# A change to a kernel

A Trainium2 kernel in raw Bass for eight cores. Each change is traced through the code before it is run; then its result is given, and at the end why.

## The inputs

From the reference program:

~~~python
D_MODEL = 1024
BATCH = 1
SEQ = 512
DEPTH = 2
DEC_BATCH = 1
DEC_SEQ = 64
PAST_LEN = 512
CHUNK = 64
N_A_LAYERS = DEPTH // 2
N_B_LAYERS = DEPTH - N_A_LAYERS
MLSTM_HEADS = 8
MLSTM_QK_DIM = D_MODEL // (2 * MLSTM_HEADS)
MLSTM_V_DIM = D_MODEL // MLSTM_HEADS
MLSTM_IN_WIDTH = 2 * MLSTM_HEADS * MLSTM_QK_DIM + MLSTM_HEADS * MLSTM_V_DIM + D_MODEL + 2 * MLSTM_HEADS
GATE_SOFTCAP = 15.0
SB_HEADS = 8
SB_HEAD_DIM = D_MODEL // SB_HEADS
SB_QUERY_BLOCK = 128
D_FF = 2816
CONV_WIDTH = 3
NORM_EPS = 1e-6
NEG_BIG = -1e30
kernel_name = "yoco_mlstm_stickbreaking_convffn_step"
_drawn_inputs = setup_inputs
def setup_inputs(seed: int = 0) -> dict:
    key = jax.random.key(seed)
    ks = jax.random.split(key, 24)
    f32 = jnp.float32
    D = D_MODEL
    def nrm(k, shape, scale):
        return jax.random.normal(k, shape, f32) * scale
    b_gates = jnp.concatenate([nrm(ks[10], (N_A_LAYERS, MLSTM_HEADS), 0.1),
                               3.0 + nrm(ks[11], (N_A_LAYERS, MLSTM_HEADS), 0.1)], axis=-1)
    return {
        'x_prompt': nrm(ks[0], (BATCH, SEQ, D), 1.0),
        'x_sample': nrm(ks[1], (DEC_BATCH, DEC_SEQ, D), 1.0),
        'cache_k': nrm(ks[2], (DEC_BATCH, PAST_LEN, SB_HEADS, SB_HEAD_DIM), 1.0),
        'cache_v': nrm(ks[3], (DEC_BATCH, PAST_LEN, SB_HEADS, SB_HEAD_DIM), 1.0),
        'state_mlstm_c': nrm(ks[4], (N_A_LAYERS, DEC_BATCH, MLSTM_HEADS, MLSTM_QK_DIM, MLSTM_V_DIM), 0.1),
        'state_mlstm_n': nrm(ks[5], (N_A_LAYERS, DEC_BATCH, MLSTM_HEADS, MLSTM_QK_DIM), 0.1),
        'state_mlstm_m': nrm(ks[6], (N_A_LAYERS, DEC_BATCH, MLSTM_HEADS), 0.5),
        'state_ffn_conv': nrm(ks[7], (DEPTH, DEC_BATCH, CONV_WIDTH - 1, D_FF), 1.0),
        'g_mix_norm': 1.0 + nrm(ks[8], (DEPTH, D), 0.02),
        'w_mlstm_in': nrm(ks[9], (N_A_LAYERS, D, MLSTM_IN_WIDTH), D ** -0.5),
        'b_mlstm_gates': b_gates,
        'g_mlstm_out': 1.0 + nrm(ks[12], (N_A_LAYERS, D), 0.02),
        'w_mlstm_out': nrm(ks[13], (N_A_LAYERS, D, D), D ** -0.5),
        'g_kv_norm': 1.0 + nrm(ks[14], (D,), 0.02),
        'w_kv': nrm(ks[15], (D, 2 * D), D ** -0.5),
        'w_sb_q': nrm(ks[16], (N_B_LAYERS, D, D), D ** -0.5),
        'w_sb_o': nrm(ks[17], (N_B_LAYERS, D, D), D ** -0.5),
        'g_ffn_norm': 1.0 + nrm(ks[18], (DEPTH, D), 0.02),
        'w_ffn_up': nrm(ks[19], (DEPTH, D, 2 * D_FF), D ** -0.5),
        'w_ffn_conv': nrm(ks[20], (DEPTH, CONV_WIDTH, D_FF), CONV_WIDTH ** -0.5),
        'b_ffn_conv': nrm(ks[21], (DEPTH, D_FF), 0.02),
        'w_ffn_down': nrm(ks[22], (DEPTH, D_FF, D), D_FF ** -0.5),
        'g_final': 1.0 + nrm(ks[23], (D,), 0.02),
    }
def setup_inputs(seed=0):
    import zlib
    import numpy as np
    out = dict(_drawn_inputs(seed))
    spreads = {}
    factors = {'state_mlstm_n': 64.0,
     'state_mlstm_m': 3.321,
     'g_mlstm_out': 4.769,
     'g_kv_norm': 8.239,
     'b_ffn_conv': 4.036,
     'g_final': 24.25,
     'cache_k': 10.779,
     'g_ffn_norm': 2.749}
    for name, (base, spread) in spreads.items():
        noise = np.random.default_rng([zlib.crc32(name.encode()), seed]).standard_normal(out[name].shape)
        drawn = base * np.exp(spread * noise) if base else spread * noise
        out[name] = __import__('jax').numpy.asarray(drawn.astype(out[name].dtype))
    for name, factor in factors.items():
        out[name] = (out[name] * factor).astype(out[name].dtype)
    return out
~~~

## The kernel

This version passes the check below. Parts that the changes do not touch are left out, as marked.

~~~python
import numpy as np
import concourse.bass as bass
import concourse.mybir as mybir
from contextlib import ExitStack
P = 128
D, KT = 1024, 8
NT, OLD = 512, 384
W = 128
TS, PAST = 64, 512
HEAD = 62
OWN = 65
SHARE = W - TS
H, PAIRS, DK, DV, DH = 8, 4, 64, 128, 128
DA = DV + 1
FF, FT = 2816, 22
# ... lines 16 to 20 left out
GROUPS, GH = 2, 4
# ... lines 22 to 24 left out
LAST = OLD
EXT = OLD + NT
RUNS = (("A", LAST), ("B", 0)) + tuple(("A", w) for w in WINDOWS) + (("A", LAST), ("B", 1))
FAST_RUNS = 2
C_MIXA, C_OUT, C_FFNA, C_KV, C_MIXB, C_FFNB = 0, 8, 16, 24, 32, 40
# ... lines 30 to 32 left out
OFF_K, OFF_V, OFF_Q, OFF_O, OFF_OUT = 0, 4, 12, 16, 24
OFF_FFN = 32
FG, LAG = FT // 2, 2
# ... lines 36 to 51 left out
OFF_VB, OFF_OB, OFF_FFNB = 0, 8, 16
NB = OFF_FFNB + len(FFN_BLOCKS)
NRAW, NSP = 14, 4
BANKS = 8
STAT_LAG = 2
# ... lines 57 to 71 left out
def ka_at(r):
    return OFF_KA + (H if paired(r) else 0)
# ... lines 74 to 79 left out
def plan():
    block, first, use, where, turns, release, fill = 0, {}, {}, [], [0] * BANKS, [], {}
    inside, nxt, held = 0, 0, ()
    for r, (kind, ws) in enumerate(RUNS):
        first[r] = block
        def new(*name, full=True):
            nonlocal nxt
            while nxt % BANKS in held:
                nxt += 1
            bank = nxt % BANKS
            assert (r,) + name not in use
            use[(r,) + name] = len(where)
            where.append((bank, turns[bank]))
            turns[bank] += 1
            nxt += 1
            if full:
                filled(*name)
            return bank
        def filled(*name):
            fill[use[(r,) + name]] = len(fill) + 1
        def ends(*name):
            release.append((True, use[(r,) + name]))
        def goes_on(n=1):
            nonlocal inside
            for _ in range(n):
                inside += 1
                release.append((False, inside))
        def four(*name):
            new(*name, full=False), goes_on(3), filled(*name), ends(*name)
# ... lines 109 to 127 stand in the diff
                goes_on(), filled("y", 0), goes_on(), new("yT", 0)
            else:
                goes_on(2), filled("y", 0)
            goes_on(), filled("y", 1), ends("y", 1)
            held = ()
        if kind == "A":
# ... lines 134 to 157 left out
            for j in range(len(NUM_HEADS)):
                new("num", j)
            four("o", 1)
            if r == 0:
# ... lines 162 to 171 stand in the diff
                new("ms", 2)
                four("qb", 1)
            else:
                new("yT", 1), new("ms", 2)
# ... lines 176 to 179 left out
        else:
# ... lines 181 to 183 left out
            for gs in (((0,), (1,)) if ws else ((0, 1),)):
# ... lines 185 to 189 left out
                if not ws:
                    four("va", 1)
                for g in gs:
                    for k in tiles:
# ... lines 194 to 203 stand in the diff
    first[len(RUNS)] = block
    return first, use, where, release, fill
# ... lines 206 to 216 stand in the diff
def split_order():
    out = {}
    for r in range(len(RUNS)):
        for o in range(FIRST[r + 1] - FIRST[r]):
# ... lines 221 to 223 left out
SPLIT = split_order()
# ... lines 225 to 227 left out
        self.stat, self.squares = {}, {}
# ... lines 229 to 233 left out
NORMS = Norms()
A_NO = {r: n for n, r in enumerate(r for r, (kind, _) in enumerate(RUNS) if kind == "A")}
B_NO = {r: n for n, r in enumerate(r for r, (kind, _) in enumerate(RUNS) if kind == "B")}
# ... lines 237 to 241 left out
class Steps:
    def __init__(self, eng, sem):
        self.eng, self.sem, self.n = eng, sem, 0
# ... lines 245 to 250 left out
    def wait(self, count):
        self.eng.wait_ge(self.sem, count)
def build(nc, A, O):
    ctx = ExitStack()
    with ctx:
        def sb(name, shape, dt=F32, scope=ctx):
            return scope.enter_context(nc.sbuf_tensor(name, shape, dt))
        def sem(name):
            return ctx.enter_context(nc.semaphore(name))
        wraw = sb("wraw", [P, NRAW, D])
        whi, wlo = sb("whi", [P, NSP, D], F32R), sb("wlo", [P, NSP, D], F32R)
        ident = sb("ident", [P, P])
# ... lines 263 to 266 left out
        out_half = sb("out_half", [P, KT])
# ... lines 268 to 291 left out
        sb("rest3", [P, 3 * KT * G_ROWS - H * DK], scope=mix)
        gcol = sb("gcol", [P, 6, H], scope=mix)
        hstat = sb("hstat", [P, 4, H], scope=mix)
# ... lines 295 to 304 stand in the diff
        sq0 = sb("sq0", [P, NSQ0, NT], scope=load)
        load.close()
        ktok = sb("ktok", [P, 4, H * DK], scope=load)
# ... lines 308 to 319 left out
        kwo = sb("kwo", [P, 3, H * DK], scope=gates)
        gates.close()
        load.close()
# ... lines 323 to 329 stand in the diff
        qb = sb("qb", [P, H, W], scope=att)
# ... lines 331 to 337 stand in the diff
        xf = sb("xf", [P, KT, 2, W], F32R, tail)
        tok, ytok = sb("tok", [P, 2, 512], scope=tail), sb("ytok", [P, D], scope=tail)
        acc, gel = sb("acc", [P, 2, 2, W], scope=tail), sb("gel", [P, 2, 2, W], scope=tail)
# ... lines 341 to 348 left out
        banks = ctx.enter_context(nc.psum_tensor("banks", [P, BANKS, 512], F32))
# ... lines 350 to 352 left out
        w_loaded = [sem(f"w_loaded{s}") for s in range(NRAW)]
        w_high, w_split, w_used = sem("w_high"), sem("w_split"), sem("w_used")
        out_full = sem("out_full")
        out_free = [sem(f"out_free{s}") for s in range(BANKS)]
        dve_done, act_done, pool_done = sem("dve_done"), sem("act_done"), sem("pool_done")
        consts_ready, psum_clear, warm_ready = sem("consts_ready"), sem("psum_clear"), sem("warm_ready")
        gain_loaded, half_loaded, half_high, w_halves = sem("gain_loaded"), sem("half_loaded"), sem("half_high"), sem("w_halves")
        par_loaded, win_loaded, gates_loaded = sem("par_loaded"), sem("win_loaded"), sem("gates_loaded")
        x_loaded = [sem(f"x_loaded{j}") for j in range(KT // 2)]
        x_first = sem("x_first")
        sq0_ready, sq0_used = sem("sq0_ready"), sem("sq0_used")
        gate_stored, dec_loaded, wb_loaded, dec_masked = sem("gate_stored"), sem("dec_loaded"), sem("wb_loaded"), sem("dec_masked")
        sq_ready, sq_used, rstd_raw = sem("sq_ready"), sem("sq_used"), sem("rstd_raw")
        x_high, x_split, rstd_ready = sem("x_high"), sem("x_split"), sem("rstd_ready")
        xq_ready, xk_high, xk_ready = sem("xq_ready"), sem("xk_high"), sem("xk_ready")
        xf_high, xf_ready, prev_ready = sem("xf_high"), sem("xf_ready"), sem("prev_ready")
        g_high, g_split = sem("g_high"), sem("g_split")
        gate_act, gate_dve = sem("gate_act"), sem("gate_dve")
# ... lines 371 to 377 stand in the diff
        spilled, spill_loaded = sem("spilled"), sem("spill_loaded")
        zc_ready, zc_log, sp_ready = sem("zc_ready"), sem("zc_log"), sem("sp_ready")
        prob_ready = sem("prob_ready")
        flag_ready, y_stat, y_raw, y_root = sem("flag_ready"), sem("y_stat"), sem("y_raw"), sem("y_root")
        y_ready = sem("y_ready")
        y_squared = sem("y_squared")
        y_stored, k_stored, tail_stored = sem("y_stored"), sem("k_stored"), sem("tail_stored")
        gbias_scaled, small_loaded, masks_loaded = sem("gbias_scaled"), sem("small_loaded"), sem("masks_loaded")
        q_cleared, gfin_loaded = sem("q_cleared"), sem("gfin_loaded")
        def fb(ap):
            return ap.bitcast(F32)
        def bank(u):
            return banks[:, WHERE[u][0], :]
        def full(eng, u):
            eng.wait_ge(out_full, FILL[u])
        def freed(ins, u):
            ins.then_inc(out_free[WHERE[u][0]], 1)
        def copied(eng, u):
            eng.wait_ge(out_free[WHERE[u][0]], WHERE[u][1] + 1)
        def multiplied(eng, b):
            ends, n = RELEASE[b]
# ... lines 399 to 402 left out
        def by_heads(ap, h=GH):
            return ap.rearrange("p (h q) -> p h q", h=h)
# ... lines 405 to 445 left out
        def _(dma):
            def load_blocks(r, start, end):
                for o in range(start, end):
# ... lines 449 to 453 left out
                    src, n = block_src(r, o)
                    dma.dma_start(wraw[:, b % NRAW, 0:n], src).then_inc(w_loaded[b % NRAW], 16)
            def run(r):
                kind, ws = RUNS[r]
                if kind == "A":
# ... lines 459 to 465 left out
                    def x_pair(j):
                        src = A["x_now"][j] if ws == LAST else A["x"][2 * j:2 * j + 2, :, ws:ws + NT].rearrange("k p t -> p k t")
# ... lines 468 to 496 left out
        def _(pe):
            mm = nc.tensor.matmul
            tr = nc.tensor.transpose
            def take(u):
                at, turn = WHERE[u]
                if turn:
                    pe.wait_ge(out_free[at], turn)
                return bank(u)
            def ready(b):
                if b in SPLIT:
                    pe.wait_ge(w_split, SPLIT[b] + 1)
# ... lines 508 to 512 left out
            def stats(r, k, first, end, column=False):
                s = NORMS.squares[r, k]
                out = bank(USE[r, "ms", k]) if first else take(USE[r, "ms", k])
                for m in range(first, end):
                    pe.wait_ge(sq_ready, KT * s + m + 1)
                    if column:
                        ins = mm(out[:, 0:1], sq[:, m % NSQ, :], mean_d[:, 0:1], start=(m == 0), stop=(m == KT - 1))
# ... lines 520 to 530 stand in the diff
                for t in range(tiles):
                    ins = tr(out[:, t * H:(t + 1) * H], rstd[0:H, t * P:(t + 1) * P], ident[0:H, 0:H])
                ins.then_inc(out_full, 1)
            def window_block(b, out, src, n, first=True, last=True, k0=0, wait=None):
                ready(b)
                for k in range(n):
                    if wait is not None:
                        wait(k0 + k)
# ... lines 539 to 546 stand in the diff
                    ins = window_block(b + j, out[:, j * W:(j + 1) * W], src, KT, wait=wait if j == 0 else None)
# ... lines 548 to 554 stand in the diff
                    for kk in range(2):
                        k = 2 * g + kk
                        if wait is not None:
                            wait(k)
                        hi, lo = halves(b + g, slice(kk * 512, (kk + 1) * 512))
                        mm(out, halves_of_x(k, 0), hi, start=(k == 0), stop=False)
# ... lines 561 to 566 stand in the diff
            def ffn(r, b0, k, y, begin=None):
                base = g_base(r)
                def up(g, j, out):
# ... lines 570 to 579 left out
                    ins.then_inc(out_full if j == 3 else w_used, 1)
                def transposed(g):
# ... lines 582 to 585 left out
                    ins.then_inc(out_full, 1)
# ... lines 587 to 598 left out
                for g in range(FG):
                    out = take(USE[r, "U", g])
# ... lines 601 to 608 stand in the diff
                    if g >= LAG:
                        for f in (2 * (g - LAG), 2 * (g - LAG) + 1):
# ... lines 611 to 621 left out
                ins.then_inc(out_full, 1)
# ... lines 623 to 633 left out
            def run_a(r, ws):
                b0, n = FIRST[r], A_NO[r]
# ... lines 636 to 724 left out
                for j, heads in enumerate(NUM_HEADS):
# ... lines 726 to 732 left out
                    ins.then_inc(out_full, 1)
                own_tokens(b0 + OFF_O + 4, USE[r, "o", 1])
                if r == 0:
                    pe.wait_ge(kw_ready, 2 * n + 2)
                    for i in range(PAIRS):
                        mm(take(USE[r, "state", i])[:, 0:2 * DA], kw_own[:, i * P:(i + 1) * P],
                           vaug[:, 3, 2 * i:2 * i + 2, :].rearrange("p e d -> p (e d)"), start=True, stop=True
                           ).then_inc(out_full, 1)
                for j in range(2):
                    out = take(USE[r, "hT", j])
                    pe.wait_ge(gated, 2 * n + j + 1)
                    for c in range(4):
# ... lines 745 to 754 stand in the diff
                    out = take(USE[r, "qb", 0])
                    for half in range(2):
                        for j in range(4):
# ... lines 758 to 765 left out
                            if half:
                                ins.then_inc(out_full if j == 3 else w_used, 1)
# ... lines 768 to 774 left out
                for c in range(2):
                    by_tokens(b0 + ka_at(r) + 4 * c, USE[r, "ka", c], lambda k, e: xk[:, k, e, :],
                              wait=None if c else (lambda k: pe.wait_ge(xk_ready, KT * n + k + 1)))
# ... lines 778 to 786 left out
            def run_b(r, general):
                b0, n, tiles = FIRST[r], B_NO[r], key_tiles(general)
# ... lines 789 to 812 left out
                def sums(g):
                    pe.wait_ge(sp_ready, zbase + (g + 1) * kts)
                    for k, tile in enumerate(tiles):
# ... lines 816 to 818 left out
                        for l in range(k, kts):
                            src, first_l = sp[:, slot(g, l), :], first_query(tiles[l])
# ... lines 821 to 856 left out
                else:
# ... lines 858 to 861 left out
                    values(r, b0 + OFF_VB, (1,))
                    sums(0)
                    sums(1)
# ... lines 865 to 878 stand in the diff
            pe.wait_ge(psum_clear, 1)
# ... lines 880 to 887 left out
        def _(act):
# ... lines 889 to 891 left out
            def split_until(end):
                while split_to[0] < end:
                    s = split_to[0]
                    c = SPLIT_BLOCKS[s]
                    if s == 0:
                        split_half(1)
                        continue
                    act.wait_ge(w_loaded[c % NRAW], 16 * (c // NRAW + 1))
                    if s >= NSP:
                        multiplied(act, SPLIT_BLOCKS[s - NSP])
                    a(whi[:, s % NSP, :], wraw[:, c % NRAW, :], ACT.Copy).then_inc(w_high, 1)
                    split_to[0] += 1
# ... lines 904 to 912 left out
            def square(s, m, src):
                if m >= NSQ:
                    act.wait_ge(sq_used, 7 * s + m - NSQ + 1)
                elif s and m == 0:
                    act.wait_ge(sq_used, 7 * s)
                a(sq[:, m % NSQ, :], src, ACT.Square).then_inc(sq_ready, 1)
            def inverse_root(u, width):
                act.preload_act_table_set(LN_EXP)
                full(act, u)
                own.link(a(nr[:, 0:width], bank(u)[:, 0:width], ACT.Ln, bias=eps[:, 0:1]))
# ... lines 923 to 928 stand in the diff
                for g in range(FG + 1):
                    ahead = s0 + splits_ahead_of(g)
                    end = s0 + FFN_SPLITS
# ... lines 932 to 942 left out
                    if g < FG:
                        u = USE[r, "U", g]
                        if g == 0:
                            act.wait_ge(rstd_ready, NORMS.stat[r, 1 - layer] + 1)
# ... lines 947 to 963 left out
            def run_a(r, ws):
                b0, n = FIRST[r], A_NO[r]
                s0 = SPLIT[b0]
                stat = [None] + [NORMS.squares[r, k] for k in (1, 2)]
# ... lines 968 to 1043 left out
                for j, heads in enumerate(NUM_HEADS):
                    u = USE[r, "num", j]
                    act.wait_ge(den_ready, len(NUM_HEADS) * n + j + 1)
                    for c, h in enumerate(heads):
                        ins = a(hsq[:, h, :], bank(u)[:, c * DA:c * DA + DV], ACT.Square, accum_out=hstat[:, 1, h:h + 1])
                    ins.then_inc(hsq_ready, 1)
# ... lines 1050 to 1063 stand in the diff
                    u = USE[r, "y", c]
                    full(act, u)
                    freed(a(ytok[:, c * 512:(c + 1) * 512], bank(u), ACT.Copy), u)
                    copied(act, USE[r, "yT", c])
                    if paired(r):
                        for m in range(4 * c, 4 * c + 4):
                            a(xq[:, m, :], x[:, m, :], ACT.Copy, scale=par[:, C_MIXB + m:C_MIXB + m + 1]).then_inc(xq_ready, 1)
                for m in range(KT):
                    square(stat[2], m, x[:, m, :])
                for m in range(KT):
                    a(xk[:, m, 0, :], x[:, m, :], ACT.Copy, scale=par[:, C_KV + m:C_KV + m + 1]).then_inc(xk_high, 1)
# ... lines 1075 to 1085 left out
                    values(r, r)
            def run_b(r, general):
# ... lines 1088 to 1094 stand in the diff
                    return GH * (W - first_query(tile))
                def softplus(g):
# ... lines 1097 to 1112 left out
                        t = zc[:, slot(g, k), 0:width(tile)]
                        a(t, t, ACT.Exp).then_inc(prob_ready, 1)
# ... lines 1115 to 1121 stand in the diff
                        softplus(g)
                        weights(g)
                        attended(g)
                else:
# ... lines 1126 to 1141 stand in the diff
                n = B_NO[r]
                act.preload_act_table_set(LN_EXP)
# ... lines 1144 to 1150 left out
                a(yst[:, 3:4], yst[:, 3:4], ACT.Exp, scale=-0.5).then_inc(y_raw, 1)
# ... lines 1152 to 1154 left out
                for c in range(2):
                    cols = slice(c * 512, (c + 1) * 512)
                    a(y2[:, cols], xy[:, cols], ACT.Copy, scale=yst[:, 4:5]).then_inc(y_ready, 1)
# ... lines 1158 to 1166 left out
        def _(dve):
# ... lines 1168 to 1170 left out
            def split_until(end):
                while split_to[0] < end:
                    s = split_to[0]
                    c = SPLIT_BLOCKS[s]
                    if s == 0:
                        split_half(1)
                        continue
                    dve.wait_ge(w_high, s + 1)
                    v.tensor_tensor(wlo[:, s % NSP, :], wraw[:, c % NRAW, :], fb(whi[:, s % NSP, :]), ALU.subtract
                                    ).then_inc(w_split, 1)
                    split_to[0] += 1
            def split_half(half):
# ... lines 1183 to 1188 left out
                v.tensor_tensor(wlo[:, 0, cols], wraw[:, 0, cols], fb(whi[:, 0, cols]), ALU.subtract).then_inc(w_halves, 1)
                if half:
                    dve.wait_ge(w_halves, 2)
# ... lines 1192 to 1200 stand in the diff
                dve.wait_ge(rstd_raw, s + 1)
                full(dve, u)
# ... lines 1203 to 1207 left out
                dve.wait_ge(rstd_ready, s + 1)
            def low_of_x(r, m, gain_):
# ... lines 1210 to 1215 stand in the diff
                tap = [par[:, taps + i * FT:taps + (i + 1) * FT] for i in range(2)]
                own.link(v.tensor_tensor(prev_taps[:, layer, :, 0], old[:, :, 1], tap[1], ALU.mult))
# ... lines 1218 to 1269 left out
            def run_a(r, ws):
                b0, n = FIRST[r], A_NO[r]
                s0 = SPLIT[b0]
                stat = [NORMS.stat[r, k] for k in range(3)]
# ... lines 1274 to 1386 left out
                def gate_heads(j):
                    copied(dve, USE[r, "o", j])
                    hs = slice(4 * j, 4 * j + 4)
# ... lines 1390 to 1394 left out
                for j, heads in enumerate(NUM_HEADS):
                    u = USE[r, "num", j]
                    full(dve, u)
                    hs = slice(heads[0], heads[-1] + 1)
# ... lines 1399 to 1406 left out
                v.scalar_tensor_tensor(out=hstat[:, 2, :], in0=hstat[:, 1, :], scalar=1.0 / DV, in1=hstat[:, 2, :], op0=ALU.mult,
                                       op1=ALU.add).then_inc(hvar_ready, 1)
                dve.wait_ge(inv_ready, n + 1)
                for j, heads in enumerate(NUM_HEADS):
                    u = USE[r, "num", j]
                    hs = slice(heads[0], heads[-1] + 1)
                    freed(v.tensor_tensor(hn[:, hs, :], heads_of(u, heads)[:, :, 0:DV],
                                          hstat[:, 3, hs].unsqueeze(2).broadcast_to([P, len(heads), DV]), ALU.mult), u)
# ... lines 1415 to 1426 stand in the diff
                        full(dve, u)
                        for e in range(2):
                            part = slice(e * DK, (e + 1) * DK)
                            ins = v.scalar_tensor_tensor(out=cst[part, i, :], in0=S[part, i, :],
                                                         scalar=wb[part, 2 * i + e, W - 1:W],
                                                         in1=bank(u)[part, e * DA:(e + 1) * DA], op0=ALU.mult, op1=ALU.add)
# ... lines 1433 to 1442 stand in the diff
                    u = USE[r, "yT", c]
                    full(dve, u)
                    t = x[:, 4 * c:4 * c + 4, :]
                    freed(v.tensor_tensor(t, by_heads(bank(u)), t, ALU.add), u)
                for m in range(KT):
                    dve.wait_ge(xk_high, KT * n + m + 1)
                    v.scalar_tensor_tensor(out=xk[:, m, 1, :], in0=x[:, m, :], scalar=par[:, C_KV + m:C_KV + m + 1],
                                           in1=fb(xk[:, m, 0, :]), op0=ALU.mult, op1=ALU.subtract).then_inc(xk_ready, 1)
# ... lines 1451 to 1473 left out
                if not paired(r):
# ... lines 1475 to 1477 left out
                    v.tensor_tensor(kT[:, :, :], kT[:, :, :], kc[:, :, :], ALU.add).then_inc(cache_added, 1)
                    for c in range(2):
                        copied(dve, USE[r, "va", c])
                    v.tensor_tensor(vv[:, :], vv[:, :], vc[:, :], ALU.add).then_inc(cache_added, 1)
# ... lines 1482 to 1488 stand in the diff
                    return GH * (W - first_query(tile))
                dve.wait_ge(masks_loaded, 2 * 16)
                def masked(g):
                    if general and g:
                        full(dve, USE[r, "av", g - 1])
                    for k, tile in enumerate(tiles):
# ... lines 1495 to 1501 left out
                        dve.sem_inc(out_free[WHERE[u][0]], 1)
                def softplus(g):
                    for k, tile in enumerate(tiles):
                        dve.wait_ge(zc_log, zb + g * kts + k + 1)
                        cols = slice(0, width(tile))
                        v.scalar_tensor_tensor(out=sp[:, slot(g, k), cols], in0=zc[:, slot(g, k), cols], scalar=0.0,
                                               in1=za[:, slot(g, k), cols], op0=ALU.max, op1=ALU.add).then_inc(sp_ready, 1)
                def weights(g):
                    for k, tile in enumerate(tiles):
                        u = USE[r, "sum", g, tile]
                        full(dve, u)
                        if not general:
                            q0 = first_query(tile)
                            at = slice(q0, q0 + W - TS)
                            v.tensor_reduce(reach[0:1, g, at], by_heads(bank(u)[0:1, 0:width(tile)])[:, :, 0:W - TS].rearrange(
# ... lines 1517 to 1544 stand in the diff
            def finish(r):
                n = B_NO[r]
                first, second = USE[r, "y", 0], USE[r, "y", 1]
                dve.wait_ge(y_squared, 2 * n + 1)
                v.tensor_scalar(yst[:, 2:3], yst[:, 0:1], 1.0 / D, EPS, ALU.mult, ALU.add).then_inc(y_stat, 1)
# ... lines 1550 to 1568 left out
        def _(pool):
# ... lines 1570 to 1582 left out
            def run_a(r, ws):
                n = A_NO[r]
                pool.wait_ge(x_loaded[KT // 2 - 1], 16 * (n + 1))
                pool.dma_start(rows[:, :, :], A["rows"][:, :, ws:ws + NT]).then_inc(rows_loaded, 16)
                pool.dma_start(c0[:, :, :], A["c0"]).then_inc(rows_loaded, 16)
                g.memset(vaug[:, :, :, DV:DA], 1.0).then_inc(ones_ready, 1)
# ... lines 1589 to 1592 left out
                for j, src in enumerate((gneg[:, OLD:NT], gwold[:, :])):
                    pool.dma_start(gate_rows[j].rearrange("o (h t) -> (o h) t", h=H), src).then_inc(gate_stored, 16)
                pool.wait_ge(gate_stored, 32 * (n + 1))
                pool.dma_start(dec[:, :, :].rearrange("p h t -> p (h t)"), gate_rows[0].broadcast_to([P, H * W])
# ... lines 1597 to 1603 stand in the diff
                pool.dma_start(vc[:, :], A["cache_v"][tile]).then_inc(cache_loaded, 16)
                if r == 0:
                    copied(pool, USE[r, "state", PAIRS - 1])
# ... lines 1607 to 1617 left out
            def last_gain():
                pool.dma_start(gfin[:, :], A["g_final"].broadcast_to([P, D])).then_inc(gfin_loaded, 16)
            def run_b(r, general):
# ... lines 1621 to 1628 left out
                else:
                    copied(pool, USE[r - 1, "qb", 1])
                    last_gain()
                    for c in range(2):
# ... lines 1633 to 1639 stand in the diff
                pool.wait_ge(tail_stored, 16 * (3 + n))
# ... lines 1641 to 1647 left out
def program(nc, shapes):
    A = {name: nc.dram_tensor("in_" + name, shape, F32, kind="ExternalInput").ap() for name, shape in shapes}
# ... lines 1650 to 1653 left out
def core_masks(core):
    ends = core_ends()
    sample = core == CORES - 1
    keys, queries = np.arange(P), np.arange(W)
    out = np.full((MASKS, P, W), NEG_BIG, np.float32)
    before = keys[:, None] < queries[None, :]
# ... lines 1660 to 1680 left out
def core_rows(core):
    ends = core_ends()
# ... lines 1683 to 1705 left out
def kernel(x_prompt, x_sample, cache_k, cache_v, state_mlstm_c, state_mlstm_n, state_mlstm_m, state_ffn_conv,
# ... lines 1707 to 1717 left out
    def columns(w):
        k, n = w.shape
        return np.ascontiguousarray(w.reshape(k // P, P, n // P, P).transpose(2, 1, 0, 3).reshape(n // P, P, k))
    def wide(w):
        k, n = w.shape
        return np.ascontiguousarray(w.reshape(k // (2 * P), 2, P, n // 512, 512).transpose(3, 0, 2, 1, 4)
                                    .reshape(n // 512 * (k // (2 * P)), P, 1024))
# ... lines 1725 to 1734 left out
    gate_bias[G_LI:G_LI + H, 0], gate_bias[G_LF:G_LF + H, 0] = b_mlstm_gates[0, :H], b_mlstm_gates[0, H:]
# ... lines 1736 to 1745 stand in the diff
    maps = []
    for core in range(CORES):
        sample = core == CORES - 1
        stream = np.zeros((EXT, D), np.float32)
# ... lines 1750 to 1800 left out
~~~

## The check

Each version is built for the chip and then run in the instruction-level simulator with its race detector on. The run must end, and the outputs must be finite and agree with the reference within bounds. A version can fail by a data race, a semaphore race, a deadlock, NaN or inf, wrong values, a read of memory that it has not written, or a refusal by the build. The simulator fills memory that was never written with NaN and refuses most reads of bytes that still belong to an earlier tile.

## Change 1, to the kernel above

~~~diff
--- before.py
+++ after.py
@@ -109,19 +109,23 @@
         def values():
             for c in range(2):
                 four("va", c)
+        def projected():
+            four("proj", 0)
+            new("proj", 1, full=False), goes_on(2), new("projT", 0), goes_on(), filled("proj", 1), ends("proj", 1)
         def ffn(k):
             nonlocal held
             y = (new("y", 0, full=False), new("y", 1, full=False))
-            held = y + (where[use[r, "ms", k]][0],)
+            held = y
             for g in range(FG):
                 new("U", g, full=False)
                 goes_on()
                 if g == 0:
-                    filled("ms", k)
-                    held = y
+                    new("projT", 1), goes_on(2), new("ms", k)
                 elif g <= LAG:
-                    new("T", g - 1)
-                goes_on(2), filled("U", g), ends("U", g)
+                    new("T", g - 1), goes_on(2)
+                else:
+                    goes_on(2)
+                filled("U", g), ends("U", g)
                 if g >= LAG:
                     goes_on(), new("T", g), goes_on()
             if kind == "A":
@@ -162,10 +166,7 @@
                 for i in range(PAIRS):
                     new("state", i)
             new("hT", 0), new("hT", 1)
-            for m in range(KT):
-                new("out", m), ends("out", m)
-                if m == STAT_LAG:
-                    new("ms", 1, full=False)
+            projected()
             ffn(1)
             if paired(r):
                 new("qb", 0, full=False), new("yT", 1), goes_on(3), filled("qb", 0), ends("qb", 0)
@@ -194,10 +195,7 @@
                         new("sum", g, k)
                 for g in gs:
                     new("av", g)
-            for m in range(KT):
-                new("ob", m), ends("ob", m)
-                if m == STAT_LAG:
-                    new("ms", 0, full=False)
+            projected()
             ffn(0)
         block = len(release)
         assert block - first[r] == blocks_of(r)
@@ -206,11 +204,11 @@
 FIRST, USE, WHERE, RELEASE, FILL = plan()
 def splits(r, o):
     if RUNS[r][0] == "A":
-        if OFF_K <= o < OFF_OUT or o >= ka_at(r):
+        if OFF_K <= o < OFF_FFN or o >= ka_at(r):
             return True
         at = o - OFF_FFN
     else:
-        if o < OFF_OB:
+        if o < OFF_FFNB:
             return True
         at = o - OFF_FFNB
     return 0 <= at < len(FFN_BLOCKS) and ffn_block_splits(FFN_BLOCKS[at])
@@ -295,10 +293,11 @@
         stream = ExitStack()
         xhl = sb("xhl", [P, 4, KT, 2, W], F32R, stream)
         stream.close()
-        tg, hn, hx = (sb("tg", [P, H, W], scope=stream), sb("hn", [P, H, DV], scope=stream), sb("hx", [P, KT, W], scope=stream))
+        tg, hn = sb("tg", [P, H, W], scope=stream), sb("hn", [P, H, DV], scope=stream)
         qw, sdec = sb("qw", [P, PAIRS, 2, W], scope=stream), sb("sdec", [P, H, W], scope=stream)
         S = sb("S", [P, PAIRS, DA], scope=stream)
-        sb("rest", [P, KT * 2 * NT - 5 * H * W - PAIRS * DA], scope=stream)
+        hx = sb("hx", [P, KT, 2, W], F32R, stream)
+        sb("rest", [P, KT * 2 * NT - 6 * H * W - PAIRS * DA], scope=stream)
         hsq = sq
         load = ExitStack()
         xraw = sb("xraw", [P, KT, NT], scope=load)
@@ -323,7 +322,10 @@
         stream.close()
         mix.close()
         late = ExitStack()
-        xq = sb("xq", [P, KT, W], scope=late)
+        queries = ExitStack()
+        xq = sb("xq", [P, KT, W], scope=queries)
+        queries.close()
+        ah_lo = sb("ah_lo", [P, KT, W], F32R, late)
         kT, vv = sb("kT", [P, H, W], scope=late), sb("vv", [P, D], scope=late)
         kc, vc = sb("kc", [P, H, W], scope=late), sb("vc", [P, D], scope=late)
         att = ExitStack()
@@ -331,7 +333,7 @@
         KTS = len(key_tiles(True))
         zc, za = sb("zc", [P, KTS, GN], scope=att), sb("za", [P, KTS, GN], scope=att)
         sp = za
-        ah = sb("ah", [P, H, W], scope=att)
+        ah = sb("ah", [P, H, W], F32R, att)
         kg, vg = sb("kg", [P, EARLIER, H, W], scope=att), sb("vg", [P, EARLIER, D], scope=att)
         att.close()
         tail = ExitStack()
@@ -371,7 +373,7 @@
         rows_loaded, ones_ready = sem("rows_loaded"), sem("ones_ready")
         kw_ready, dec_shift, dec_ready, qw_ready = sem("kw_ready"), sem("dec_shift"), sem("dec_ready"), sem("qw_ready")
         den_ready, hsq_ready, hvar_ready, inv_ready = sem("den_ready"), sem("hsq_ready"), sem("hvar_ready"), sem("inv_ready")
-        tanh_ready, gated = sem("tanh_ready"), sem("gated")
+        gated, hx_high, hx_ready, ah_high = sem("gated"), sem("hx_high"), sem("hx_ready"), sem("ah_high")
         conv_ready, gelu_ready, hid_ready = sem("conv_ready"), sem("gelu_ready"), sem("hid_ready")
         f_high, f_split, rows_taken = sem("f_high"), sem("f_split"), sem("rows_taken")
         cache_loaded, cache_added = sem("cache_loaded"), sem("cache_added")
@@ -520,11 +522,6 @@
                     else:
                         ins = mm(out[:, 0:W], mean_d[:, :], sq[:, m % NSQ, :], start=(m == 0), stop=(m == KT - 1))
                     ins.then_inc(out_full if m == KT - 1 else sq_used, 1)
-            def lagging_stats(r, k, m):
-                if m >= STAT_LAG:
-                    stats(r, k, m - STAT_LAG, m - STAT_LAG + 1, True)
-            def last_stats(r, k):
-                stats(r, k, KT - STAT_LAG, KT, True)
             def roots_by_tokens(u, stat, tiles):
                 out = take(u)
                 pe.wait_ge(rstd_ready, stat + 1)
@@ -539,8 +536,6 @@
                     ins = mm(out, wraw[:, b % NRAW, k * P:(k + 1) * P], src[:, k0 + k, :],
                              start=(first and k == 0), stop=(last and k == n - 1))
                 return ins
-            def whole_block(b, u, src, wait=None):
-                window_block(b, take(u)[:, 0:W], src, KT, wait=wait).then_inc(out_full, 1)
             def four_blocks(b, u, src, wait=None, behind_first=None):
                 out = take(u)
                 for j in range(4):
@@ -548,7 +543,7 @@
                     ins.then_inc(out_full if j == 3 else w_used, 1)
                     if j == 0 and behind_first is not None:
                         behind_first()
-            def by_tokens(b, u, halves_of_x, wait=None):
+            def by_tokens(b, u, halves_of_x, wait=None, behind_second=None):
                 out = take(u)
                 for g in range(4):
                     ready(b + g)
@@ -561,6 +556,17 @@
                         mm(out, halves_of_x(k, 0), lo, start=False, stop=False)
                         ins = mm(out, halves_of_x(k, 1), hi, start=False, stop=(k == KT - 1))
                     ins.then_inc(out_full if g == 3 else w_used, 1)
+                    if g == 1 and behind_second is not None:
+                        behind_second()
+            def projected(r, b, halves_of_x, wait):
+                by_tokens(b, USE[r, "proj", 0], halves_of_x, wait)
+                by_tokens(b + 4, USE[r, "proj", 1], halves_of_x, behind_second=lambda: projection_turned(r, 0))
+            def projection_turned(r, c):
+                copied(pe, USE[r, "proj", c])
+                out = take(USE[r, "projT", c])
+                for j in range(4):
+                    ins = tr(out[:, j * W:(j + 1) * W], ytok[:, (4 * c + j) * P:(4 * c + j + 1) * P], ident[:, :])
+                ins.then_inc(out_full, 1)
             def values(r, b, parts=(0, 1)):
                 for c in parts:
                     by_tokens(b + 4 * c, USE[r, "va", c], lambda k, e: xk[:, k, e, :])
@@ -601,8 +607,10 @@
                     for j in range(4):
                         up(g, j, out)
                         if j == 0 and g == 0:
-                            last_stats(r, k)
-                        elif j == 0 and g <= LAG:
+                            projection_turned(r, 1)
+                        elif j == 2 and g == 0:
+                            stats(r, k, 0, KT, True)
+                        elif j == 0 and 0 < g <= LAG:
                             transposed(g - 1)
                         elif j == 1 and g == LAG and begin is not None:
                             begin()
@@ -745,10 +753,7 @@
                         h = 4 * j + c
                         ins = tr(out[:, c * W:(c + 1) * W], hn[:, h, :], ident[:, :])
                     ins.then_inc(out_full, 1)
-                for m in range(KT):
-                    whole_block(b0 + OFF_OUT + m, USE[r, "out", m], hx,
-                                wait=(lambda k: copied(pe, USE[r, "hT", k // 4])) if m == 0 else None)
-                    lagging_stats(r, 1, m)
+                projected(r, b0 + OFF_OUT, lambda k, e: hx[:, k, e, :], lambda k: pe.wait_ge(hx_ready, KT * n + k + 1))
                 y = [take(USE[r, "y", c]) for c in range(2)]
                 ffn(r, b0 + OFF_FFN, 1, y)
                 if paired(r):
@@ -865,14 +870,11 @@
                     values_there()
                     attend(0)
                     attend(1)
-                for m in range(KT):
-                    whole_block(b0 + OFF_OB + m, USE[r, "ob", m], ah,
-                                wait=(lambda k: copied(pe, USE[r, "av", k // GH])) if m == 0 else None)
-                    lagging_stats(r, 0, m)
+                projected(r, b0 + OFF_OB, lambda k, e: (ah_lo if e else ah)[:, k, :], lambda k: copied(pe, USE[r, "av", k // GH]))
                 y = [take(USE[r, "y", c]) for c in range(2)]
                 def x_added():
                     for m in range(KT):
-                        copied(pe, USE[r, "ob", m])
+                        copied(pe, USE[r, "projT", m // 4])
                         mm(y[m // 4][:, (m % 4) * P:(m % 4 + 1) * P], x[:, m, :], ident[:, :], start=(m % 4 == 0), stop=False)
                 ffn(r, b0 + OFF_FFNB, 0, y, x_added)
             pe.wait_ge(warm_ready, 1)
@@ -923,6 +925,20 @@
                 a(nr[:, 0:width], nr[:, 0:width], ACT.Exp, scale=-0.5).then_inc(rstd_raw, 1)
             def high_of_x(r, m, gain_):
                 a(xf[:, m, 0, :], x[:, m, :], ACT.Copy, scale=par[:, gain_ + m:gain_ + m + 1]).then_inc(xf_high, 1)
+            def residual(r, so, s1, gain_, squares):
+                split_until(so + 6)
+                for c in range(2):
+                    u = USE[r, "proj", c]
+                    if c:
+                        split_until(s1 + 3)
+                    full(act, u)
+                    freed(a(ytok[:, c * 512:(c + 1) * 512], bank(u), ACT.Copy), u)
+                    split_until(s1 + 4 if c else so + H)
+                    copied(act, USE[r, "projT", c])
+                    for m in range(4 * c, 4 * c + 4):
+                        high_of_x(r, m, gain_)
+                    for m in range(4 * c, 4 * c + 4):
+                        square(squares, m, x[:, m, :])
             def ffn(r, layer, s0, b0):
                 base = g_base(r)
                 bias = C_CONV + layer * 4 * FT + 3 * FT
@@ -1050,14 +1066,18 @@
                 act.wait_ge(hvar_ready, n + 1)
                 own.link(a(hstat[:, 2, :], hstat[:, 2, :], ACT.Ln))
                 a(hstat[:, 3, :], hstat[:, 2, :], ACT.Exp, scale=-0.5).then_inc(inv_ready, 1)
+                split_until(s0 + 26)
                 output_gate(1)
                 act.preload_act_table_set(LN_EXP)
                 s1 = SPLIT[b0 + OFF_FFN]
-                for m in range(KT):
-                    split_until(s1 + min(m + 1, NSP))
-                    copied(act, USE[r, "out", m])
-                    high_of_x(r, m, C_FFNA)
-                    square(stat[1], m, x[:, m, :])
+                so = SPLIT[b0 + OFF_OUT]
+                split_until(so + 4)
+                for j in range(2):
+                    full(act, USE[r, "hT", j])
+                    for k in range(4 * j, 4 * j + 4):
+                        a(hx[:, k, 0, :], bank(USE[r, "hT", j])[:, (k % 4) * W:(k % 4 + 1) * W], ACT.Copy, scale=out_half[:, k:k + 1]
+                          ).then_inc(hx_high, 1)
+                residual(r, so, s1, C_FFNA, stat[1])
                 inverse_root(USE[r, "ms", 1], 1)
                 ffn(r, 0, s1, b0 + OFF_FFN)
                 for c in range(2):
@@ -1088,7 +1108,8 @@
                 n, tiles = B_NO[r], key_tiles(general)
                 kts, zb = len(tiles), z_base(r)
                 act.preload_act_table_set(LN_EXP)
-                split_until(SPLIT[FIRST[r] + OFF_VB] + H)
+                so = SPLIT[FIRST[r] + OFF_OB]
+                split_until(so)
                 def slot(g, k):
                     return k if general else g * kts + k
                 def width(tile):
@@ -1115,7 +1136,7 @@
                 def attended(g):
                     u = USE[r, "av", g]
                     full(act, u)
-                    freed(a(ah[:, g * GH:(g + 1) * GH, :], by_heads(bank(u)), ACT.Copy), u)
+                    a(ah[:, g * GH:(g + 1) * GH, :], by_heads(bank(u)), ACT.Copy).then_inc(ah_high, 1)
                 if general:
                     values(r, r - 1)
                     for g in range(GROUPS):
@@ -1126,16 +1147,14 @@
                     softplus(0)
                     softplus(1)
                     values(r, r - 1)
+                    split_until(so + 2)
                     weights(0)
                     weights(1)
+                    split_until(so + 3)
                     attended(0)
                     attended(1)
                 s1 = SPLIT[FIRST[r] + OFF_FFNB]
-                for m in range(KT):
-                    split_until(s1 + min(m + 1, NSP))
-                    copied(act, USE[r, "ob", m])
-                    high_of_x(r, m, C_FFNB)
-                    square(NORMS.squares[r, 0], m, x[:, m, :])
+                residual(r, so, s1, C_FFNB, NORMS.squares[r, 0])
                 inverse_root(USE[r, "ms", 0], 1)
                 ffn(r, 1, s1, FIRST[r] + OFF_FFNB)
             def finish(r):
@@ -1192,9 +1211,6 @@
                     dve.sem_inc(w_split, 1)
             def spread_roots(h, first=0):
                 return rstd[:, first:first + W].unsqueeze(1).broadcast_to([P, h, W])
-            def add_to(u, dst):
-                full(dve, u)
-                freed(v.tensor_tensor(dst, bank(u)[:, 0:W], dst, ALU.add), u)
             def refine(s, u, width):
                 t = rstd_t[:, 0:width]
                 r_ = nr[:, 0:width]
@@ -1210,6 +1226,16 @@
                 dve.wait_ge(xf_high, KT * r + m + 1)
                 v.scalar_tensor_tensor(out=xf[:, m, 1, :], in0=x[:, m, :], scalar=par[:, gain_ + m:gain_ + m + 1],
                                        in1=fb(xf[:, m, 0, :]), op0=ALU.mult, op1=ALU.subtract).then_inc(xf_ready, 1)
+            def residual(r, so, s1, gain_):
+                split_until(so + H)
+                for c in range(2):
+                    u = USE[r, "projT", c]
+                    full(dve, u)
+                    t = x[:, 4 * c:4 * c + 4, :]
+                    freed(v.tensor_tensor(t, by_heads(bank(u)), t, ALU.add), u)
+                    for m in range(4 * c, 4 * c + 4):
+                        low_of_x(r, m, gain_)
+                    split_until(s1 + 3 + c)
             def taps_of_cache(layer):
                 taps, at = C_CONV + layer * 4 * FT, C_PREV + layer * 2 * FT
                 old = par[:, at:at + 2 * FT].rearrange("p (f i) -> p f i", i=2)
@@ -1415,12 +1441,21 @@
                 for j, heads in enumerate(NUM_HEADS):
                     copied(dve, USE[r, "num", j])
                 gate_heads(0)
+                split_until(s0 + 26)
                 gate_heads(1)
+                so = SPLIT[b0 + OFF_OUT]
+                split_until(so + 4)
                 for j in range(2):
                     u = USE[r, "hT", j]
-                    full(dve, u)
-                    freed(v.tensor_tensor(hx[:, 4 * j:4 * j + 4, :], by_heads(bank(u)),
-                                          out_half[:, 4 * j:4 * j + 4].unsqueeze(2).broadcast_to([P, 4, W]), ALU.mult), u)
+                    dve.wait_ge(hx_high, KT * n + 4 * j + 4)
+                    for k in range(4 * j, 4 * j + 4):
+                        ins = v.scalar_tensor_tensor(out=hx[:, k, 1, :], in0=bank(u)[:, (k % 4) * W:(k % 4 + 1) * W],
+                                                     scalar=out_half[:, k:k + 1], in1=fb(hx[:, k, 0, :]), op0=ALU.mult,
+                                                     op1=ALU.subtract)
+                        ins.then_inc(hx_ready, 1)
+                    dve.wait_ge(hx_ready, KT * n + 4 * j + 4)
+                    dve.sem_inc(out_free[WHERE[u][0]], 1)
+                split_until(so + 6)
                 if r == 0:
                     for i in range(PAIRS):
                         u = USE[r, "state", i]
@@ -1433,10 +1468,7 @@
                         freed(ins, u)
                 dve.wait_ge(win_loaded, 16 * (n + 1))
                 s1 = SPLIT[b0 + OFF_FFN]
-                for m in range(KT):
-                    split_until(s1 + min(m, NSP))
-                    add_to(USE[r, "out", m], x[:, m, :])
-                    low_of_x(r, m, C_FFNA)
+                residual(r, so, s1, C_FFNA)
                 refine(stat[1], USE[r, "ms", 1], 1)
                 ffn(r, 0, ws == LAST, s1, b0 + OFF_FFN)
                 for c in range(2):
@@ -1482,7 +1514,8 @@
             def run_b(r, general):
                 n, tiles = B_NO[r], key_tiles(general)
                 kts, zb = len(tiles), z_base(r)
-                split_until(SPLIT[FIRST[r] + OFF_VB] + H)
+                so = SPLIT[FIRST[r] + OFF_OB]
+                split_until(so)
                 def slot(g, k):
                     return k if general else g * kts + k
                 def width(tile):
@@ -1517,28 +1550,35 @@
                                 "p h q -> p q h"), AX.X, ALU.max)
                         cols = slice(0, width(tile))
                         freed(v.tensor_tensor(zc[:, slot(g, k), cols], bank(u)[:, cols], zc[:, slot(g, k), cols], ALU.add), u)
+                def low_of_attended(g):
+                    u = USE[r, "av", g]
+                    dve.wait_ge(ah_high, GROUPS * n + g + 1)
+                    hs = slice(g * GH, (g + 1) * GH)
+                    freed(v.tensor_tensor(ah_lo[:, hs, :], by_heads(bank(u)), fb(ah[:, hs, :]), ALU.subtract), u)
                 if general:
                     for g in range(GROUPS):
                         masked(g)
                         softplus(g)
                         weights(g)
+                        low_of_attended(g)
                 else:
                     masked(0)
                     masked(1)
                     softplus(0)
                     softplus(1)
+                    split_until(so + 2)
                     weights(0)
                     weights(1)
+                    split_until(so + 3)
+                    low_of_attended(0)
+                    low_of_attended(1)
                     copied(dve, USE[r, "sum", 1, MASK_LAST])
                     own.link(v.tensor_tensor(reach[0:1, 0, :], reach[0:1, 0, :], reach[0:1, 1, :], ALU.max))
                     own.link(v.tensor_tensor(reach[0:1, 0, :], reach[0:1, 0, :], slack[0:1, :], ALU.add))
                     own.link(v.tensor_reduce(reach_h[0:1, 0:1], reach[0:1, 0, :], AX.X, ALU.max))
                     v.tensor_scalar(flag[0:1, 0:1], reach_h[0:1, 0:1], -REACH, None, ALU.is_gt).then_inc(flag_ready, 1)
                 s1 = SPLIT[FIRST[r] + OFF_FFNB]
-                for m in range(KT):
-                    split_until(s1 + min(m, NSP))
-                    add_to(USE[r, "ob", m], x[:, m, :])
-                    low_of_x(r, m, C_FFNB)
+                residual(r, so, s1, C_FFNB)
                 refine(NORMS.stat[r, 0], USE[r, "ms", 0], 1)
                 ffn(r, 1, True, s1, FIRST[r] + OFF_FFNB)
                 dve.wait_ge(gfin_loaded, 16 * (n + 1))
@@ -1597,7 +1637,7 @@
                                ).then_inc(dec_loaded, 16)
                 pool.dma_start(wb[:, :, :].rearrange("p h t -> p (h t)"), gate_rows[1].broadcast_to([P, H * W])
                                ).then_inc(wb_loaded, 16)
-                copied(pool, USE[r, "out", KT - 1])
+                copied(pool, USE[r, "projT", 1])
                 tile = EARLIER if ws == LAST else WINDOWS.index(ws)
                 pool.wait_ge(conv_ready, g_base(r) + FG)
                 pool.dma_start(kc[:, :, :], A["cache_k"][tile]).then_inc(cache_loaded, 16)
@@ -1633,7 +1673,7 @@
                         copied(pool, USE[r, "va", c])
                     pool.dma_start(O["v"], vv[:, :]).then_inc(k_stored, 16)
                 if general:
-                    copied(pool, USE[r, "ob", KT - 1])
+                    copied(pool, USE[r, "projT", 1])
                     last_gain()
                 pool.wait_ge(rows_taken, 2 * FG * (n + 1))
                 pool.dma_start(O["conv"], conv_rows[:, :, :, :]).then_inc(tail_stored, 16)
@@ -1736,10 +1776,10 @@
     shared = {
         "wk": wide(w_k), "wq": wide(w_q), "wo": wide(w_o), "wv": wide(w_v),
         "wg": np.ascontiguousarray(w_g.reshape(KT, P, G_ROWS).transpose(1, 0, 2).reshape(P, KT * G_ROWS)),
-        "wout": columns(w_mlstm_out[0]),
+        "wout": wide(w_mlstm_out[0]),
         **{f"up{n}": wide(pairs(w_ffn_up[n])) for n in range(2)},
         **{f"down{n}": np.ascontiguousarray(w_ffn_down[n].reshape(FT, P, D)) for n in range(2)},
-        "wka": wide(w_kv[:, :D]), "wva": wide(w_kv[:, D:]), "wqb": columns(w_sb_q[0]), "wob": columns(w_sb_o[0]),
+        "wka": wide(w_kv[:, :D]), "wva": wide(w_kv[:, D:]), "wqb": columns(w_sb_q[0]), "wob": wide(w_sb_o[0]),
         "gbias": gate_bias, "g_final": np.ascontiguousarray(g_final.reshape(1, D)),
     }
     ends = core_ends()
~~~

### Trace

1. Hunks in order.
- `plan`: adds `projected()` and reorders group 0 of `ffn`; `held` is now only the two y banks. Eight `out`/`ob` banks become `proj`, `projT`.
- `splits`: `wout` and `wob` blocks are now split.
- SBUF: `hx` becomes [P,KT,2,W] F32R behind `S`; `xq` shares bytes with the new `ah_lo`; `ah` becomes F32R.
- Semaphores: `tanh_ready` goes; `hx_high`, `hx_ready`, `ah_high` come.
- PE: `projected`, `projection_turned`, whole `stats` in group 0; `x_added` waits on `projT`.
- ACT and DVE: `residual`, halves of `hx` and `ah`, moved `split_until`.
- Pool: waits on `projT` 1. Host: `wide` for both weights.

2. Does the plan match PE's increments? `four("proj", 0)` gives three w_used, then an out_full; `by_tokens` does that for g=0..2 and 3. For `proj` 1: `goes_on(2)` (g=0,1), `new("projT", 0)`, `goes_on()` (g=2), `filled` (g=3). The code calls `behind_second` after g==1's increment, so projT 0's out_full precedes proj 1's. Group 0 of ffn: w_used for j=0, projT 1, w_used for j=1 and 2, ms, then U at j=3. The code has `j == 0 and g == 0` and `j == 2 and g == 0`. The counts agree; groups 1 and 2 keep T after j=0, and 3 onward none there. Eight blocks remain eight.

3. Banks. Let hT 0 be bank b. Then hT 1 b+1, proj 0 b+2, proj 1 b+3, projT 0 b+4, y b+5 and b+6, U0 b+7, projT 1 b, ms b+1, U1 b+2, T0 b+3. Do open groups share a bank? U0 (b+7), the y banks, projT 1 and ms are all distinct. In run 0 the four states stand at b+4..b+7, so projT 0 waits for state 0. DVE frees it after `split_until(so + 6)`, whose last high half needs block so+1 multiplied. That is proj 0's second block and does not need projT 0, so no cycle forms there.

4. Ring of four split slots, NSP=4. ACT's `split_until(so + 4)` needs up to so-1, the last o 1 block, already issued. `split_until(s0 + 26)` is so+2, with so = s0+24: it needs blocks 20 and 21, the first two of o 1, not `output_gate(1)`. In `residual`, so+7 needs so+3, which fills proj 0: met, since `full(act, u)` precedes it. At c=1, s1+2 needs so+6, proj 1's third block, behind projT 0. PE's projT 0 needs only proj 0 copied, which ACT did. Then s1+3 needs so+7, and ACT has seen proj 1 full. DVE's `split_until(s1 + 3 + c)` waits on high halves ACT issued before its next block. The rings advance.

5. Could group 0 wait on x that needs its own projT 1? `up` uses the `wide` layout, two k per block: j=0 reads k 0,1, j=1 2,3, j=2 4,5. projT 1 comes after j=0, which needs only low halves 0 and 1, from projT 0. For k=4..7 ACT issues all four `high_of_x` before any square, so a square blocked on `sq_used` does not block DVE's low halves. `stats` after j=2 then consumes the squares: 7 w-free `sq_used` and one out_full, as before. This works for a ring of four squares too.

6. hx writes. ACT: `full(act, USE[r, "hT", j])`, Copy with `scale=out_half`, `then_inc(hx_high, 1)`. DVE waits `KT * n + 4 * j + 4`: 4, then 8 in the first run. So ACT has left bank j before DVE reads it; while DVE reads bank b, ACT reads b+1. That meets the Trainium skill's rule on PSUM that two engines may not access one bank × quadrant at once. The bank is freed after `dve.wait_ge(hx_ready, ...)`. PE waits `KT * n + k + 1`. DVE has one PSUM input, legal. Who writes `out_half`, and how ACT is ordered behind that, is left out; DVE already used it in the passing code.

7. ah and ah_lo. `attended` increments ah_high; DVE waits `GROUPS * n + g + 1`, subtracts from bank av and frees it; PE's `copied` for av therefore covers both halves. ah_lo sits on xq: xq's last reader is the qb matmul, upstream of av. The next xq write follows the run's y and yT, after PE's ob products. Ordered both ways.

8. ytok. ACT writes columns c, frees proj c; PE's `copied(pe, ...)` precedes the transposes. Its rewrite for y comes after y is full, later in PE order, and the Trainium skill states that matmuls complete in program order. In run B ytok shares bytes with att: in words, xf takes 0..2047, tok ..3071, ytok 3072..4095; ah starts at 1024+2·KTS·GN. KTS is left out; with GN 512 three tiles already put ah at 4096, clear of ytok. Reads of zc and sp by PE precede proj 0.

9. ytok in run A. Counting from mix's start, late takes 5120 words, xf 5120..7167, ytok 8192..9215. Stream begins after left-out mix tensors at P0. Old hx was at P0+2048..3071 and was read by all eight out blocks while xf was being written, so P0 is at least 5120 or at most 2048. In the first case S starts at 9216 or above and new hx at 9732 or above, both clear of ytok. In the second, hx could meet xf or ytok. The sizes that decide are not printed; moving hx behind S fits the first case. Stream's sum holds: 6144+516+1532 = 8192.

10. hx reaches into xhl tile 3 (from word 6144 on), read by `own_tokens` for o 1. Closed.

11. Values: proj is tokens × 512; four transposes give features 4c+j by tokens, added to x[:, 4c:4c+4]. `wide` orders column block, then k pair, as `by_tokens` reads. `x_added` waits on projT m//4. DVE's `low_of_x` waits xf_high, which ACT raises only after copying projT, that is after the add finished. Pool's `copied` on projT 1 comes after all hx reads.

12. Weighing: no printed line yields a fault. The riskiest access is ACT's ytok write beside PE's hx reads for proj 1, closed by hx's place behind S if P0 is at least 5120; otherwise a data race would be met first. The unseen ordering of `out_half` is a smaller doubt. The forecast is a pass.

Verdict before the run: it passes the check (chance of passing: 75 in 100).

### Result

The version passed the check.

## Why change 1 passed

A near version failed with a data race:

~~~text
PsumBankConflict: PSUM bank conflict (core 0): DVE READ(banks) and the earlier Activation READ(banks) both use PSUM bank 2, partitions 0-31, and nothing orders them: the earlier instruction is Activation instruction #94 and engine DVE is only synchronized with Activation instructions through #91.
Prior Instruction I-12060 : ACT Activation out=[dt.float32r@hx_set+768:[[2048, 128], [1, 128]]] in=[dt.float32@banks_set+1408:[[4096, 128], [1, 128]], 0, dt.float32@out_half_set+3:[[8, 128], [1, 1]], 0] func=ActivationFunctionType.Copy  update:S[hx_high]++1
[cut]
~~~

From that version to this one:

~~~diff
--- before.py
+++ after.py
@@ -1448,6 +1448,6 @@
                 for j in range(2):
                     u = USE[r, "hT", j]
+                    dve.wait_ge(hx_high, KT * n + 4 * j + 4)
                     for k in range(4 * j, 4 * j + 4):
-                        dve.wait_ge(hx_high, KT * n + k + 1)
                         ins = v.scalar_tensor_tensor(out=hx[:, k, 1, :], in0=bank(u)[:, (k % 4) * W:(k % 4 + 1) * W],
                                                      scalar=out_half[:, k:k + 1], in1=fb(hx[:, k, 0, :]), op0=ALU.mult,
~~~

The easiest place to break was the two-engine read of one PSUM bank while `hx` is split. For each hT unit, ACT copies four column blocks of the bank into the high halves, and DVE reads the same four again for the low halves.

The near version waited inside the loop, `dve.wait_ge(hx_high, KT * n + k + 1)`. DVE could start on block 0 after one ACT copy while ACT went on in that bank.

The message fits. Output offset 768 is 3 × 256, so k = 3. Input offset 1408 is 2 × 512 + 384, bank 2, fourth block. That is Activation instruction #94, with DVE ordered only through #91. The message prints no DVE operand; likely it was the k = 0 read.

The rule is in the message and in the Trainium skill's PSUM page: two engines may not access one bank × quadrant at once, two reads included.

This version waits once, for `KT * n + 4 * j + 4`, so all four ACT reads are complete before DVE's first. ACT may then read hT 1, but that is the next bank. PE gets the bank back only through `dve.sem_inc(out_free[WHERE[u][0]], 1)`, placed behind the wait on `hx_ready`.

On a chip. No chip run of this version is shown, and a pass in the simulator leaves that open.

The trace in hindsight. The forecast was right. Step 6 decided it: it took the waits as 4, then 8, concluded that ACT has left the bank before DVE reads it, and cited the bank rule. Step 12 nevertheless ranked the `ytok` bytes as the riskiest access; the near version broke at step 6's place.

No step's conclusion is false, but two wordings are. Step 4's "needs only proj 0 copied" leaves out the bank wait in `take`, which step 3 covers for run 0. Step 11's "after copying projT" is no copy by ACT: `copied(act, USE[r, "projT", c])` waits until DVE's add has freed the bank.

The offsets in steps 8 and 9 recount correctly. Step 9 rested on sizes left out (where the stream begins), step 6 on the unseen writer of `out_half`, step 5 on the left-out body of `up`. The pass shows that the simulator's detector found no race at any of them; it does not print the base that step 9 lacked.

To carry over. When a change makes ACT and DVE both read the same PSUM bank, check that the second engine's wait covers the first engine's last access to that bank, not only the access to the columns it needs.
